# A change to a kernel

A Trainium2 kernel in raw Bass. Each change is traced through the code before it is run; then its result is given, and at the end why.

## The inputs

From the reference program:

~~~python
D_MODEL = 1024
BATCH = 1
SEQ = 256
DEPTH = 2
DEC_BATCH = 8
DEC_SEQ = 4
PAST_LEN = 1024
PAGE_SIZE = 128
N_HEADS = 8
N_KV = 2
HEAD_DIM = 64
GROUP = N_HEADS // N_KV
CMP_LEN = 32
CMP_STRIDE = 16
SEL_BLOCK = 64
N_SEL = 16
WINDOW = 512
Q_BLOCK = 128
ROPE_THETA = 10000.0
SSM_HEADS = 8
SSM_HEAD_DIM = 64
SSM_INNER = SSM_HEADS * SSM_HEAD_DIM
SSM_GROUPS = 2
SSM_STATE = 64
SSM_CONV = 4
SSM_CONV_DIM = SSM_INNER + 2 * SSM_GROUPS * SSM_STATE
SSM_CHUNK = 128
SC_DIM = 512
SC_WIDTH = 3
N_BRANCH = 3
BRANCH_DIM = 512
D_FF = 2816
N_EXPERTS = 8
TOP_K = 2
D_FF_EXPERT = 3584
N_DENSE = (DEPTH + 1) // 2
N_MOE = DEPTH // 2
EPS = 1e-6
NEG_INF = -1e30
FORCED_SCORE = 1e4
Q_DIM = N_HEADS * HEAD_DIM
KV_DIM = N_KV * HEAD_DIM
SPLITS = (Q_DIM, 6 * KV_DIM, 3 * N_HEADS, SSM_INNER, SSM_CONV_DIM, SSM_HEADS, SC_DIM, SC_DIM, SC_DIM, N_BRANCH * D_MODEL)
IN_DIM = sum(SPLITS)
kernel_name = 'nsa_ssd_shortconv_gated_hybrid_step'
~~~

The reference program's inputs, by name, type and shape:

~~~text
x_prompt: float32 [1, 256, 1024]
x_sample: float32 [8, 4, 1024]
cache_nsa_pages: float32 [2, 80, 128, 4, 2, 64]
cache_nsa_window: float32 [2, 8, 512, 2, 2, 64]
state_ssm: float32 [2, 8, 8, 64, 64]
state_ssm_conv: float32 [2, 8, 3, 768]
state_shortconv: float32 [2, 8, 2, 512]
page_table: int32 [8, 8]
norm_mix: float32 [2, 1024]
w_in: float32 [2, 1024, 7200]
q_norm: float32 [2, 64]
k_norm: float32 [2, 3, 64]
w_cmp: float32 [2, 2, 32, 64, 64]
ssm_conv_w: float32 [2, 4, 768]
ssm_conv_b: float32 [2, 768]
ssm_dt_bias: float32 [2, 8]
ssm_a_log: float32 [2, 8]
ssm_d: float32 [2, 8]
ssm_norm: float32 [2, 512]
sc_conv_w: float32 [2, 3, 512]
w_branch: float32 [2, 3, 512, 1024]
w_out: float32 [2, 1024, 1024]
norm_ffn: float32 [2, 1024]
ffn_w_gate: float32 [1, 1024, 2816]
ffn_w_up: float32 [1, 1024, 2816]
ffn_w_down: float32 [1, 2816, 1024]
moe_router: float32 [1, 1024, 8]
moe_w_gate: float32 [1, 8, 1024, 3584]
moe_w_up: float32 [1, 8, 1024, 3584]
moe_w_down: float32 [1, 8, 3584, 1024]
~~~

## The kernel

This version passes the check below. Parts that the changes do not touch are left out, as marked.

~~~python
import math
from contextlib import ExitStack
import numpy as np
import concourse.bass as bass
from concourse import mybir
D, DEPTH = 1024, 2
TP, NB, TD = 256, 8, 4
TS = NB * TD
T = TP + TS
PAST, PAGE, WIN = 1024, 128, 512
NPG = PAST // PAGE
NH, NKV, HD, GRP = 8, 2, 64, 4
STRIDE, NCS, NCP = 16, 63, 15
SEL, NMID = 64, 14
SSMI, SSMN, XBC, SC = 512, 64, 768, 512
FF, FE, NE = 2816, 3584, 8
EPS, NEG = 1e-6, -1e30
P = 128
KD = D // P
# ... lines 20 to 22 left out
MARKS = 32
# ... lines 24 to 27 left out
NQKV = 10
REST = ([("x", j) for j in range(6)] + [("z", j) for j in range(4)] + [(k, j) for j in range(4) for k in "ch"]
        + [("b", j) for j in range(4)])
NREST = len(REST)
EARLY = 3
# ... lines 33 to 36 left out
MERGE = [(br, m) for br in (0, 2, 1) for m in range(KD)]
GROUPS = [range(u, u + 2) for u in range(0, 2 * KD, 2)] + [range(u, u + 4) for u in range(2 * KD, 3 * KD, 4)]
NCMPB = 16
CPG = PAGE // STRIDE
JP = STRIDE // 2
# ... lines 42 to 49 left out
assert (MIX_BLOCKS % BPS, FFN_BLOCKS % BPS, EXP_BLOCKS % BPS, EXP_SLOTS % RING) == (0, 0, 0, 0)
MORE = (MAX_PASSES - NE) // UNROLL
# ... lines 52 to 57 stand in the diff
GU_LAST = (2, 6)
F_A = 4 * FCH
# ... lines 60 to 64 left out
def constants():
    c = {}
    eye = np.eye(P, dtype=np.float32)
# ... lines 68 to 76 stand in the diff
            rot[m + HD // 2, m] = -1.0
        else:
            rot[m - HD // 2, m] = 1.0
    c["rot"] = rot
# ... lines 81 to 95 left out
    tb, tt = np.arange(TS) // TD, np.arange(TS) % TD
# ... lines 97 to 102 left out
    same = tb[:, None] == tb[None, :]
# ... lines 104 to 119 left out
    for br in range(3):
# ... lines 121 to 141 left out
def build(nc, xT_in, consts, params, wstream, page_table, cmp_pages, slc_pages, win_kT, win_v, win_rows,
# ... lines 143 to 145 left out
    V, A = nc.vector, nc.scalar
    with ExitStack() as ctx:
# ... lines 148 to 151 left out
        xT_ = sb("xT", KD * T)
        xn_ = sb("xn", KD * T)
        tmp_ = sb("tmp", KD * T)
# ... lines 155 to 158 left out
        pages = sb("pages", 3 * 4096 + 512)
        cst = sb("cst", N_CONST)
# ... lines 161 to 167 stand in the diff
        slot_tok = sb("slot_tok", 1, i32)
        turn = sb("turn", 2)
        row_of = sb("row_of", 2 * 3, i32)
        def view(t, off, *dims):
            n = int(np.prod(dims))
            ap = t[:, off:off + n]
            if len(dims) == 2:
                ap = ap.rearrange("p (a b) -> p a b", b=dims[1])
            elif len(dims) == 3:
                ap = ap.rearrange("p (a b c) -> p a b c", b=dims[1], c=dims[2])
            elif len(dims) == 4:
                ap = ap.rearrange("p (a b c d) -> p a b c d", b=dims[1], c=dims[2], d=dims[3])
            return ap
        xT, xn, tmp = (view(t, 0, KD, T) for t in (xT_, xn_, tmp_))
        oN, oS, oC = (view(t, 0, 4, T) for t in (oN_, oS_, oC_))
# ... lines 183 to 191 left out
        qkv = ra(NQKV, T)
        vtok = ra(3, 3, P)
# ... lines 194 to 197 left out
        kvT = [(ra(HALF, NCS), ra(HALF, NCS)), (view(oC_, 0, HALF, NCS), view(oC_, HALF * NCS, HALF, NCS))]
        kcTp, vcTp = ra(NCP + 1), ra(NCP + 1)
        vcp = ra(P)
        kx = pages[:, 3 * 4096:].rearrange("p (n k j g c) -> p n k j g c", n=2, k=2, j=JP, g=NKV)
# ... lines 202 to 207 stand in the diff
        rs_ = Region(scratch)
        qbd = rs_(NB, 32)
# ... lines 210 to 261 left out
        early, late = view(reg, 0, 3, D), view(reg, 3 * D, 3, D)
# ... lines 263 to 271 left out
        cnt, runs, en1, en2, en3 = (rm(NE) for k in range(5))
        le, lei = rm(16, NE), rm(16, NE)
        tabf = rm(3 * 16)
        def C(name, rows=P):
            a, n = CONST_AT[name]
            return cst[0:rows, a:a + n]
        def PR(l, name, i=0, n=1):
            a, _ = PAR_AT[name]
            a += l * N_PAR + i
            return par[:, a:a + n]
# ... lines 282 to 286 left out
        psum = [ctx.enter_context(nc.psum_tensor(f"bank{i}", [P, 512], f32)) for i in range(8)]
        bank_full = [sem(f"bank_full{i}") for i in range(8)]
        bank_free = [sem(f"bank_free{i}") for i in range(8)]
# ... lines 290 to 297 stand in the diff
                 "oS_ready part_sum merged_ready cnt_ready pick_ready table_ready zero_ready "
                 "re_sub re_exp kv_done hp_done hs_done cc_done win_done dve_chain act_chain zeroed y_done "
                 "oC_ready hs_in kxk_ready kxv_ready xtok_ready rows_out idx_ready xrow_in turn_ready rows_ready y_rows_out early_in0 early_in1 early_in2 late_in0 late_in1 late_in2 tile_ready sT_ready rT_ready").split()
        S = {n: sem(n) for n in names}
# ... lines 302 to 305 left out
        def filled(key, it=None):
            u = use_of[key]
            n = u // 8 + 1
            return bank_full[u % 8], n if it is None else it * (MOE_USES // 8) + n
        def released(key, it=None, back=0):
            u = use_of[key]
            n = u // 8 + 1 - back * (MOE_USES // 8)
            return bank_free[u % 8], n if it is None else it * (MOE_USES // 8) + n
        def bank_of(key):
            return psum[use_of[key] % 8]
        def free(key):
            return bank_free[use_of[key] % 8]
# ... lines 318 to 353 left out
        def _(pe):
# ... lines 355 to 357 left out
            def bank(key):
                u = uses[0]
                uses[0] += 1
                use_of[key] = u
                if u >= 8:
                    pe.wait_ge(bank_free[u % 8], u // 8)
                return psum[u % 8], bank_full[u % 8]
# ... lines 365 to 376 left out
            def product(key, n, rhs, width=T, w=wblock):
                ps, done = bank(key)
                for k in range(n):
                    wb, release = w()
                    mm = nc.tensor.matmul(ps[:, 0:width], wb, rhs(k), start=(k == 0), stop=(k == n - 1))
# ... lines 382 to 403 stand in the diff
                    pe.wait_ge(S["xn_ready"], KD * 2 * l + k + 1)
                    return xn[:, k, :]
                product(("in", l, 0), KD, xn_tile)
                ps, done = bank(("smallP", l))
# ... lines 408 to 412 left out
                if l == 0:
                    pe.wait_ge(S["tables_in"], 16)
                pe.wait_ge(S["sT_ready"], l + 1)
                ps, done = bank(("small", l))
# ... lines 417 to 452 stand in the diff
                        pe.wait_ge(*fill_at[f][1:])
                    blocks_of = [2 * NPG, 2 * NPG + (2 if hf == 0 else 0)]
                    src = [pages[:, page_slot(f):page_slot(f) + 256 * n].rearrange(
                        "p (n k j g c) -> p n k j g c", n=n, k=2, j=JP, g=NKV) for f, n in zip(fills, blocks_of)]
                    for kind in range(2):
                        out = [bank(("cmp", l, hf, kind, k)) for k in range(2)]
                        if hf == 0:
                            pe.wait_ge(S[("kxk_ready", "kxv_ready")[kind]], l + 1)
# ... lines 461 to 489 left out
                pe.wait_ge(S["vcT_ready"], 3 * l + 2)
                ps, done = bank(("vcp", l))
                nc.tensor.transpose(ps[0:NCP, 0:P], vcTp[:, 0:NCP], ident).then_inc(done, 1)
                pe.wait_ge(S["vtok_ready"], l + 1)
# ... lines 494 to 508 left out
                def pair_transposes(m):
                    w, nkc = pair_width(m)
                    for g in range(NKV):
                        s = S_p[g][:, 0:GRP * w * nkc].rearrange("p (r k) -> p r k", r=GRP)
                        pe.wait_ge(S["norm_ready"], 12 * l + 2 * m + g + 1)
# ... lines 514 to 518 left out
                def pair_out(m):
                    br = PAIRS[m][1]
                    w, nkc = pair_width(m)
                    pe.wait_ge(S["pt_ready"], 6 * l + m + 1)
# ... lines 523 to 529 left out
                pe.wait_ge(S["vc_ready"], 3 * l + 1)
# ... lines 531 to 542 left out
                for hf in range(2):
                    it = 2 * l + hf
                    kcT, vcT = kvT[hf]
                    pe.wait_ge(S["vcT_ready"], 3 * l + 2 + hf)
# ... lines 547 to 558 left out
                    nc.tensor.matmul(ps[:, 0:NCS], C("group_sum"), S_c[:, 0:NCS], start=True, stop=True).then_inc(done, 1)
# ... lines 560 to 562 left out
                    pe.wait_ge(S["vc_ready"], 3 * l + 2 + hf)
# ... lines 564 to 620 left out
                def merge_gates(q):
                    for u in GROUPS[q]:
                        product(("gate", l, u), KD, lambda k: xn[:, k, :])
# ... lines 624 to 633 left out
                for c in range(NCHUNK):
                    t0, n = TILES[c]
# ... lines 636 to 645 left out
                        nc.tensor.matmul(ps[:, 0:w], C("ones", n), decay[0:n, part * 512:part * 512 + w],
                                         start=True, stop=True).then_inc(done, 1)
# ... lines 648 to 653 left out
                    nc.tensor.transpose(ps[0:n, 0:P], xbcc[:, 4, t0:t0 + n], ident).then_inc(done, 1)
# ... lines 655 to 668 left out
                    for j in range(2):
# ... lines 670 to 677 left out
                        for b in steps:
                            for g, h2 in corners:
                                gd, hg = slice(HD * g, HD * g + HD), 2 * j + h2
                                lhs = hT[gd, hg, :] if c == 1 else hs[gd, b, hg, :]
# ... lines 682 to 699 left out
                    else:
                        pe.wait_ge(S["bm_ready"], l + 1)
                        for b2 in range(NB // 2):
# ... lines 703 to 706 left out
                                                          bm[0:n, 2 * b2 + i, g * HD:(g + 1) * HD],
                                                          xtl[0:n, g * 256:(g + 1) * 256], start=True, stop=True)
# ... lines 709 to 719 stand in the diff
                for m in range(KD):
                    product(("o", l, m), KD, lambda k: merged[:, k, :])
# ... lines 722 to 730 left out
            for k in range(KD):
                pe.wait_ge(S["xn_ready"], KD * (2 * DEPTH - 1) + k + 1)
# ... lines 733 to 755 left out
                nc.tensor.matmul(ps[:, 0:NE], C("ones", n), mask[0:n, tt, :], start=(tt == 0), stop=(tt == 2))
# ... lines 757 to 759 left out
                    nc.tensor.matmul(o, C("ones")[:, 0:n], mask[:, t2, :], start=(t2 == 0), stop=False)
                mm = nc.tensor.matmul(o, C("before", n)[:, 0:n], mask[0:n, tt, :], start=(tt == 0), stop=True)
# ... lines 762 to 799 left out
            with pe.Fori(0, n_it) as it:
                for i in [it * UNROLL + n for n in range(UNROLL)]:
# ... lines 802 to 864 left out
                    for k in range(NFE):
# ... lines 866 to 873 left out
                        for q, (t, n0) in enumerate(DN_B):
                            mm = quad(psB, q, 256, he[:, k, QT * t:QT * t + QT], c0 + n0, k == 0, k == NFE - 1)
                        if k == NFE - 1:
                            mm.then_inc(doneB, 1)
                    assert at[0] == MOE_USES and slot[0] == EXP_SLOTS - 1
# ... lines 879 to 887 stand in the diff
            for s in range(RING):
                load(s, bass.ds(s, 1))
                if s == 1:
                    sp.dma_start(cst[:, FIRST_CONST:], consts[:, FIRST_CONST:]).then_inc(S["tables_in"], 16)
            known = PRE_SLOTS + RING
            def weights(a, b):
                rounds = (b - a) // RING
                if rounds > 1:
                    with sp.Fori(0, rounds) as i:
                        for j in range(RING):
                            pos = (a + j) % RING
                            sp.wait_ge(w_free[pos], i + (a + j) // RING)
                            load(pos, bass.ds(i * RING + (a + j), 1))
                    a += rounds * RING
                for s in range(a, b):
                    sp.wait_ge(w_free[s % RING], s // RING)
                    load(s % RING, bass.ds(s, 1))
            sp.wait_ge(S["ptab_in"], 16)
            at = RING
            for f in SP_FILLS:
# ... lines 908 to 912 left out
                if back_key:
                    sp.wait_ge(*filled(back_key))
                page_fill(sp, f)
            weights(at, known)
            sp.wait_ge(S["table_ready"], 1)
            n_pass = sp.value_load(passes[0:1, 32:33], min_val=NE, max_val=MAX_PASSES)
            def pass_slots(i, ex, first, last):
                for s in range(first, last):
                    pos = (PRE_SLOTS + s) % RING
                    sp.wait_ge(w_free[pos], i * (EXP_SLOTS // RING) + (PRE_SLOTS + s) // RING)
# ... lines 923 to 930 left out
            for tt, (t0, n) in enumerate(TILES):
                sp.wait_ge(S["tile_ready"], tt + 1)
                sp.dma_start(y_out[t0:t0 + n, :], res[tt][0:n, :]).then_inc(S["y_done"], 16)
            sp.wait_ge(S["y_done"], 48)
        @block.gpsimd
        def _(pool):
            pool.dma_start(ptab[0:1, :], page_table).then_inc(S["ptab_in"], 16)
            pool.wait_ge(S["ptab_in"], 16)
# ... lines 939 to 956 left out
            for l in range(DEPTH):
# ... lines 958 to 960 left out
                pool.wait_ge(S["qk_ready"], l + 1)
                pool.dma_start(kv_out[l], qkv[:, 4:10, :]).then_inc(S["kv_done"], 16)
# ... lines 963 to 983 left out
            for tt, (t0, n) in enumerate(TILES):
                pool.dma_start(tok_rows[t0:t0 + n, :], xtok[0:n, tt, :]).then_inc(S["rows_out"], 16)
# ... lines 986 to 1004 left out
        def _(act):
            chain, marks = [0], [0]
            def link(ins):
                chain[0] += 1
                ins.then_inc(S["act_chain"], 1)
                act.wait_ge(S["act_chain"], chain[0])
            def copy(out, in_):
                return A.activation(out, in_, ACT.Copy)
            def evac(key, out, cols, rows=P, name=None):
                act.wait_ge(*filled(key))
                ps = bank_of(key)
                src = ps[0:rows, 0:cols]
                if len(out.shape) == 3:
                    src = src.rearrange("p (a b) -> p a b", b=out.shape[2])
                copy(out, src).then_inc(free(key), 1)
            def evac_cmp(key, out, prompt=None):
# ... lines 1021 to 1023 left out
                if prompt is not None:
                    last = copy(prompt, ps[:, 2 * (NCS + 1) + 1:2 * (NCS + 1) + 1 + NCP])
                last.then_inc(free(key), 1)
            def signal(name):
                marks[0] += 1
# ... lines 1029 to 1054 stand in the diff
                act.wait_ge(*filled(("smallP", l)))
                copy(tmp[:, 7, :], bank_of(("smallP", l))[:, 0:T]).then_inc(free(("smallP", l)), 1)
                signal("sT_ready")
                qkv_tile(1)
                act.wait_ge(*filled(("small", l)))
                ps = bank_of(("small", l))
                copy(small[0:TS, 2, :], ps[0:TS, 64:96]).then_inc(S["small_ready"], 1)
                copy(small[:, 0:2, :], ps[:, 0:64].rearrange("p (a b) -> p a b", a=2)).then_inc(free(("small", l)), 1)
                act.wait_ge(*released(("small", l)))
                A.activation(gates[0:TS, 2, :], small[0:TS, 2, 0:24], ACT.Sigmoid)
                A.activation(gates[:, 0:2, :], small[:, 0:2, 0:24], ACT.Sigmoid).then_inc(S["gates_ready"], 1)
# ... lines 1066 to 1069 left out
                copy(gT[0:24, :], ps[0:24, 0:TS]).then_inc(free(("gT", l)), 1)
                signal("gT_ready")
                for i in range(5, 8):
                    qkv_tile(i)
# ... lines 1074 to 1095 stand in the diff
                        return
                    key = ("rest", l, i)
                    act.wait_ge(*filled(key))
                    ps = bank_of(key)
                    if kind == "x":
                        copy(xbcp[:, j, 3:3 + TP], ps[:, 0:TP])
                        copy(xbcp[:, j, 3 + TP:].rearrange("p (b k) -> p b k", b=NB)[:, :, 3:],
                             ps[:, TP:T].rearrange("p (b k) -> p b k", b=NB)).then_inc(free(key), 1)
                    elif kind == "z":
                        A.activation(oS[:, j, :], ps[:, 0:T], ACT.Silu).then_inc(free(key), 1)
                    elif kind == "c":
                        if j >= 2:
                            act.wait_ge(*released(("rest", l, REST.index(("h", j - 2)))))
# ... lines 1109 to 1115 stand in the diff
                        evac_cmp(("cmp", l, 0, kind, k), o[:, 2 * k:2 * k + 2, :], op[:, 0:NCP] if k else None)
                    signal("vcT_ready")
                evac(("vcp", l), vcp[0:NCP, :], P, NCP)
                signal("vc_ready")
                def pair_exp(m):
                    w, nkc = pair_width(m)
                    for g in range(NKV):
                        s = S_p[g][:, 0:GRP * w * nkc].rearrange("p (r k) -> p r k", r=GRP)
                        act.wait_ge(S["smax"], 12 * l + 2 * m + g + 1)
# ... lines 1125 to 1127 left out
                        e.then_inc(S["exp_ready"], 1)
# ... lines 1129 to 1144 left out
                for hf in range(2):
# ... lines 1146 to 1151 left out
                    A.activation(S_c[:, 0:NCS], S_c[:, 0:NCS], ACT.Exp, bias=smx[:, 0:1], accum_out=ssm[:, 0:1]).then_inc(S["sc_exp"], 1)
# ... lines 1153 to 1167 left out
                A.activation(ea, PR(l, "a_log", 0, NH), ACT.Exp).then_inc(S["ea_ready"], 1)
                act.wait_ge(S["spa"], l + 1)
                A.activation(sp_e, sp_e, ACT.Exp, scale=-1.0).then_inc(S["sp_exp"], 1)
                def sigmoid(q):
                    for u in GROUPS[q]:
# ... lines 1173 to 1179 left out
                        A.activation(gate_buffer(u), bank_of(key)[:, 0:T], ACT.Sigmoid).then_inc(free(key), 1)
# ... lines 1181 to 1183 left out
                A.activation(xbcc, xbcc, ACT.Silu).then_inc(S["xbcc_ready"], 1)
                sigmoid(2)
                for c in range(NCHUNK):
# ... lines 1187 to 1192 left out
                    A.activation(tail[0:n, :], tail[0:n, :], ACT.Exp).then_inc(S["tl_ready"], 1)
                    act.wait_ge(S["seg_ready"], cc + 1)
                    A.activation(eB[:, 0:w], eB[:, 0:w], ACT.Exp).then_inc(S["eb_ready"], 1)
                    A.activation(decay[0:n, 0:w], decay[0:n, 0:w], ACT.Exp).then_inc(S["dec_exp"], 1)
                    evac(("btok", cc), btok[0:n, :], P, n)
                    signal("btok_ready")
                    sigmoid(2 * c + 3)
                act.wait_ge(S["y_ready"], l + 1)
                A.activation(tmp[:, 0:4, :], oS, ACT.Square).then_inc(S["ysq_ready"], 1)
# ... lines 1202 to 1208 stand in the diff
                act.wait_ge(S["hp_done"], 16 * (l + 1))
                rms(l, 1)
                if l == 0:
                    for f in range(NFD):
# ... lines 1213 to 1216 left out
                        A.activation(gs_[:, f % 2, :], ps[:, 0:T], ACT.Silu).then_inc(free(("fg", f)), 1)
            act.wait_ge(S["re_sub"], 1)
            A.activation(re, re, ACT.Exp).then_inc(S["re_exp"], 1)
# ... lines 1220 to 1226 left out
            def take(key, out, rows, cols, it):
# ... lines 1228 to 1232 left out
                copy(out, src).then_inc(free(key), 1)
# ... lines 1234 to 1242 left out
            with act.Fori(0, n_it) as it:
                for i in [it * UNROLL + n for n in range(UNROLL)]:
                    def silu(r, cols):
# ... lines 1246 to 1251 left out
                        A.activation(sg[:, r % 3, 0:cols], bank_of(key)[:, 0:cols], ACT.Silu).then_inc(free(key), 1)
# ... lines 1253 to 1274 left out
                    copy(yS[0:QT, 512:D], ps[CAP:P, 0:512]).then_inc(free(("dn", 0)), 1)
# ... lines 1276 to 1279 left out
        def _(dve):
            chain, marks = [0], [0]
            def link(ins):
                chain[0] += 1
                ins.then_inc(S["dve_chain"], 1)
                dve.wait_ge(S["dve_chain"], chain[0])
            def signal(name):
# ... lines 1287 to 1320 stand in the diff
                        for n in range(2):
                            last = V.tensor_copy(kx[HD * p2:HD * p2 + HD, n, 0, :, g, :],
                                                 qkv[HD * g:HD * g + HD, 4, n * P:n * P + P].rearrange("p (c j q) -> p q j c", q=2, j=JP)[:, p2])
                last.then_inc(S["kxk_ready"], 1)
                def pair_softmax(m):
# ... lines 1326 to 1334 left out
                    for g in range(NKV):
# ... lines 1336 to 1345 left out
                        V.tensor_reduce(mx[:, g, :], s, AX.X, ALU.max, negate=True).then_inc(S["smax"], 1)
                def pair_norm(m):
# ... lines 1348 to 1350 left out
                    dve.wait_ge(S["gates_ready"], l + 1)
                    for g in range(NKV):
                        s = S_p[g][:, 0:GRP * w].rearrange("p (r k) -> p r k", r=GRP)
                        dve.wait_ge(S["exp_ready"], 12 * l + 2 * m + g + 1)
                        link(V.reciprocal(rsum, ssum[:, g, :]))
                        gate = gates[:, qt, g * 12:(g + 1) * 12].rearrange("p (r k) -> p r k", k=3)[:, :, br]
# ... lines 1357 to 1359 left out
                        V.tensor_tensor(s, s, bc(coef, 2, w), ALU.mult).then_inc(S["norm_ready"], 1)
# ... lines 1361 to 1370 left out
                def rest(i):
                    kind, j = REST[i]
                    if kind != "h":
                        return
                    key = ("rest", l, i)
                    dve.wait_ge(*released(("rest", l, i - 1)))
                    dve.wait_ge(*filled(key))
                    ps = bank_of(key)
                    V.tensor_tensor(chp[:, j, 2:2 + TP], ps[:, 0:TP], scc[:, j % 2, 0:TP], ALU.mult)
                    V.tensor_tensor(chp[:, j, 2 + TP:].rearrange("p (b k) -> p b k", b=NB)[:, :, 2:],
                                    ps[:, TP:T].rearrange("p (b k) -> p b k", b=NB),
                                    scc[:, j % 2, TP:T].rearrange("p (b k) -> p b k", b=NB), ALU.mult)\
                        .then_inc(free(key), 1)
# ... lines 1384 to 1408 left out
                for hf in range(2):
# ... lines 1410 to 1462 left out
                    for g in range(NKV):
                        gd = slice(HD * g, HD * g + HD)
                        acc = [osam[gd, k, :].rearrange("p (b r t) -> p b r t", b=HALF, r=GRP) for k in range(2)]
                        for br in range(3):
# ... lines 1467 to 1477 left out
                            if br == 2:
                                t0 = TP + 16 * hf
# ... lines 1480 to 1523 left out
                def merge(q):
                    for u in GROUPS[q]:
                        m = MERGE[u][1]
                        gate = gate_buffer(u)
                        dve.wait_ge(*released(("gate", l, u)))
# ... lines 1529 to 1531 left out
                        V.tensor_tensor(dst, ps[:, 0:T], gate, ALU.mult).then_inc(free(("proj", l, u)), 1)
                        if u >= KD:
# ... lines 1534 to 1538 left out
                            V.tensor_tensor(merged[:, m, :], merged[:, m, :], gate, ALU.add).then_inc(S["part_sum"], 1)
# ... lines 1540 to 1547 left out
                for c in range(NCHUNK):
                    t0, n = TILES[c]
# ... lines 1550 to 1625 left out
                    else:
# ... lines 1627 to 1637 left out
                            V.tensor_tensor(hv, hv, ps[:, 0:512].rearrange("p (b h d) -> p b h d", b=2, h=GRP), ALU.add)\
                                .then_inc(free(("hsd", l, b2)), 1)
# ... lines 1640 to 1649 stand in the diff
                dve.wait_ge(S["hs_done"], 16 * (l + 1))
                dve.wait_ge(S["hp_done"], 16 * (l + 1))
                signal("merged_ready")
                for m in range(KD):
                    dve.wait_ge(*filled(("o", l, m)))
                    ps = bank_of(("o", l, m))
                    V.tensor_tensor(xT[:, m, :], xT[:, m, :], ps[:, 0:T], ALU.add).then_inc(free(("o", l, m)), 1)
                dve.wait_ge(*released(("o", l, KD - 1)))
                rms(l, 1, "norm_ffn")
                if l == 0:
# ... lines 1660 to 1665 left out
                    for m in range(KD):
                        dve.wait_ge(*filled(("fd", m)))
                        ps = bank_of(("fd", m))
                        V.tensor_tensor(xT[:, m, :], xT[:, m, :], ps[:, 0:T], ALU.add).then_inc(free(("fd", m)), 1)
# ... lines 1670 to 1788 left out
def weight_stream(a):
    out = np.empty((N_SLOTS * BPS, P, P), np.float32)
    at = 0
    def put(b):
        nonlocal at
        b = b.reshape(-1, P, P)
        out[at:at + len(b)] = b
        at += len(b)
    for l in range(DEPTH):
# ... lines 1798 to 1805 left out
        rest = [blocks(kinds[kind][:, j * P:(j + 1) * P]) for kind, j in REST]
        put(np.stack(rest[:EARLY]))
        put(cm)
        put(np.stack(rest[EARLY:EARLY + CMP1_RESTS]))
        put(cm)
        put(np.stack(rest[EARLY + CMP1_RESTS:]))
# ... lines 1812 to 1822 stand in the diff
            put(blocks(a["ffn_w_down"][0]))
# ... lines 1824 to 1832 left out
def layer_params(a):
    out = np.zeros((P, DEPTH, N_PAR), np.float32)
    def put(l, name, v):
        at, n = PAR_AT[name]
        out[:, l, at:at + n] = v.reshape(P, n)
    for l in range(DEPTH):
# ... lines 1839 to 1847 left out
        put(l, "dt_bias", np.tile(a["ssm_dt_bias"][l], (P, 1)))
        put(l, "a_log", np.tile(a["ssm_a_log"][l], (P, 1)))
# ... lines 1850 to 1856 left out
def kernel(**inputs):
# ... lines 1858 to 1902 left out
    rows = kv[:, :, 0:2].reshape(DEPTH, T, 4, NKV, HD)
# ... lines 1904 to 1917 left out
    return tuple(np.ascontiguousarray(v) for v in (
        y[:TP].reshape(1, TP, D), y[TP:].reshape(NB, TD, D), nsa_p, nsa_s, win_p, win_s, ssm_p, ssm_s,
        conv_p, conv_s, sc_p, sc_s))
~~~

## The check

Each version is built for the chip and then run in the instruction-level simulator with its race detector on. The run must end, and the outputs must be finite and agree with the reference within bounds. A version can fail by a data race, a semaphore race, a deadlock, NaN or inf, wrong values, a read of memory that it has not written, or a refusal by the build. The simulator fills memory that was never written with NaN and refuses most reads of bytes that still belong to an earlier tile. The race detector takes semaphore waits and drains, with what follows from them, as order. Queue order serves between TensorE's matmuls and transposes, except in the row-tile case below; on another engine it does not order a compute instruction's write after an earlier compute instruction's read, whatever the distance. It also counts as data races, when nothing orders them, two engines on one PSUM bank and 32-partition quadrant, reads included; two matmuls from different row tiles of one tiling mode into one bank and quadrant; and two Pool instructions in which different Q7 cores both read or both write the same 16 partitions, the cores being counted from each operand's start partition. A wait on an engine's compute instruction covers its earlier compute instructions. Most reads of SBUF or PSUM bytes last written under another tensor's name are refused, padding included.

## Change 1, to the kernel above

~~~diff
--- before.py
+++ after.py
@@ -52,6 +52,7 @@
 TILES = [(0, 128), (128, 128), (256, 32)]
 NCHUNK = 3
 QT = 32
+TQ = T // 4
 FCH = 4 * P
 GU_A = [[(0, 0), (1, 0), (2, 0), (0, 1)], [(1, 1), (2, 1), (0, 2), (1, 2)], [(2, 2), (0, 3), (1, 3), (2, 3)]]
 GU_B = [[(0, 4), (1, 4), (2, 4), (0, 5)], [(1, 5), (2, 5), (0, 6), (1, 6)]]
@@ -68,9 +69,13 @@
     i = np.arange(P)
     c["eps"] = np.full((P, 1), EPS, np.float32)
     c["zero"] = np.zeros((P, 1), np.float32)
+    sp = np.zeros((P, 4, P), np.float32)
+    for r in range(4):
+        sp[QT * r, r, 0:HD] = sp[QT * r + QT // 2, r, HD:] = 1
+    c["spread"] = sp.reshape(P, -1)
+    c["ones"] = np.ones((P, P), np.float32)
     c["ident"] = eye
-    c["ones"] = np.ones((P, P), np.float32)
-    c["head_ones"] = (i[:, None] // HD == i[None, :] // HD).astype(np.float32)
+    c["head_ones"] = (i[:, None] // HD == np.arange(QT)[None, :] // (QT // 2)).astype(np.float32)
     rot = np.zeros((P, P), np.float32)
     for m in range(P):
         if m % HD < HD // 2:
@@ -161,7 +166,7 @@
         par = sb("par", DEPTH * N_PAR)
         std = sb("std", T)
         mark = sb("mark", 2 * MARKS)
-        REG = 12100
+        REG = 11600
         reg = sb("phase_region", REG)
         ptab = sb("ptab", NB * NPG, i32)
         passes = sb("passes", 3 * 16, i32)
@@ -202,6 +207,8 @@
         mx, ssum, rsum, coef = ra(2, GRP), ra(2, GRP), ra(GRP), ra(GRP)
         scratch = ra.at
         rq = view(reg, scratch, 7, T)
+        qk_std = view(reg, scratch + 7 * T, 7 * TQ)
+        std_q = std[:, 0:TQ]
         rp = Region(scratch)
         S_p = [rp(1024), rp(1024)]
         PT_p = [rp(2, 4 * P), rp(2, 4 * P)]
@@ -290,8 +297,8 @@
         w_full = [sem(f"w_full{i}") for i in range(RING)]
         w_free = [sem(f"w_free{i}") for i in range(RING)]
         pg_full = [sem(f"pg_full{i}") for i in range(6)]
-        names = ("const_in tables_in x_in ptab_in sq_ready xn_ready x_ready small_ready gates_ready qkv_ready qksq_ready "
-                 "qk_normed qk_ready vtok_ready vcT_ready vc_ready smax exp_ready norm_ready pt_ready "
+        names = ("const_in par_in tables_in x_in0 x_in1 ptab_in sq_ready xn_ready x_ready small_ready gates_ready qkv_ready qksq_ready "
+                 "inv_ready qkinv_ready rot_cos qk_ready vtok_ready vcT_ready vc_ready smax exp_ready norm_ready pt_ready "
                  "qbd_ready scmax sc_exp pc_ready ptc_ready ssmax ss_exp pts_ready orow_ready gT_ready attn_done "
                  "st_in xbcc_raw xbcc_ready cols_ready spa sp_exp ea_ready dD_ready eb_ready seg_ready dec_exp "
                  "dec_ready tl_sub tl_ready cp_ready xdt_ready btok_ready h_ready bm_ready y_ready ysq_ready "
@@ -382,22 +389,31 @@
                     if release is not None:
                         mm.then_inc(release, 1)
                 mm.then_inc(done, 1)
-            def column_sum(key, n, lhs, rhs):
+            def strip_sums(key, n, lhs, rhs):
                 ps, done = bank(key)
                 for k in range(n):
-                    mm = nc.tensor.matmul(ps[:, 0:T], lhs, rhs(k), start=(k == 0), stop=(k == n - 1))
+                    x = rhs(k)
+                    for r in range(4):
+                        mm = nc.tensor.matmul(ps[QT * r:QT * r + QT, 0:TQ], lhs, x[:, TQ * r:TQ * r + TQ],
+                                              start=(k == 0), stop=(k == n - 1))
+                mm.then_inc(done, 1)
+            def spread(key, x):
+                ps, done = bank(key)
+                for r in range(4):
+                    mm = nc.tensor.matmul(ps[:, TQ * r:TQ * r + TQ], C("spread")[:, P * r:P * r + P], x, start=True, stop=True)
                 mm.then_inc(done, 1)
             def rms_sum(l, which):
-                ps, done = bank(("ss", l, which))
-                for k in range(KD):
+                def square(k):
                     pe.wait_ge(S["sq_ready"], KD * (2 * l + which) + k + 1)
-                    mm = nc.tensor.matmul(ps[:, 0:T], C("ones"), tmp[:, k, :], start=(k == 0), stop=(k == KD - 1))
-                mm.then_inc(done, 1)
+                    return tmp[:, k, :]
+                strip_sums(("ss", l, which), KD, C("ones")[:, 0:QT], square)
+                pe.wait_ge(S["inv_ready"], 3 * l + 2 * which + 1)
+                spread(("ssb", l, which), std_q)
             def normed_tile(k):
                 pe.wait_ge(S["xn_ready"], KD + k + 1)
                 return xn[:, k, :]
             ident = C("ident")
-            pe.wait_ge(S["const_in"], 32)
+            pe.wait_ge(S["const_in"], 16)
             for l in range(DEPTH):
                 rms_sum(l, 0)
                 def xn_tile(k):
@@ -417,36 +433,48 @@
                 for tt, (t0, n) in enumerate(TILES):
                     mm = nc.tensor.matmul(ps[0:n, 32 * tt:32 * tt + 32], tmp[:, 7, t0:t0 + n], C("stack"), start=True, stop=True)
                 mm.then_inc(done, 1)
+                def rotate(i):
+                    pe.wait_ge(*released(("in", l, i)))
+                    ps, done = bank(("rot", l, i))
+                    nc.tensor.matmul(ps[:, 0:T], C("rot"), qkv[:, i, :], start=True, stop=True).then_inc(done, 1)
                 for i in range(2, 5):
                     product(("in", l, i), KD, lambda k: xn[:, k, :])
+                    rotate(i - 2)
                 pe.wait_ge(S["gates_ready"], l + 1)
                 ps, done = bank(("gT", l))
                 nc.tensor.transpose(ps[0:24, 0:TS], gates[0:TS, 2, :], C("ident", TS)[:, 0:TS]).then_inc(done, 1)
                 for i in range(5, 8):
                     product(("in", l, i), KD, lambda k: xn[:, k, :])
+                    rotate(i - 2)
                 pe.wait_ge(S["gT_ready"], l + 1)
                 ps, done = bank(("gB", l))
                 for j in range(12):
                     mm = nc.tensor.matmul(ps[:, j * TS:(j + 1) * TS], C("gate_sel", 24)[:, j * P:(j + 1) * P],
                                           gT[0:24, :], start=True, stop=True)
                 mm.then_inc(done, 1)
-                for i in range(8, NQKV):
-                    product(("in", l, i), KD, lambda k: xn[:, k, :])
+                product(("in", l, 8), KD, lambda k: xn[:, k, :])
+                rotate(6)
+                ps, done = bank(("qkss", l))
                 for i in range(7):
                     pe.wait_ge(S["qksq_ready"], 7 * l + i + 1)
-                    column_sum(("qkss", l, i), 1, C("head_ones"), lambda k: tmp[:, i, :])
+                    for r in range(4):
+                        mm = nc.tensor.matmul(ps[QT * r:QT * r + QT, TQ * i:TQ * i + TQ], C("head_ones"),
+                                              tmp[:, i, TQ * r:TQ * r + TQ], start=True, stop=True)
+                mm.then_inc(done, 1)
+                product(("in", l, 9), KD, lambda k: xn[:, k, :])
+                def rest(i):
+                    product(("rest", l, i), KD, lambda k: xn[:, k, :])
+                rest(0)
                 pe.wait_ge(S["qkv_ready"], l + 1)
                 for tt, (t0, n) in enumerate(TILES):
                     ps, done = bank(("vt", l, tt))
                     for br in range(3):
                         mm = nc.tensor.transpose(ps[0:n, br * P:(br + 1) * P], qkv[:, 7 + br, t0:t0 + n], ident)
                     mm.then_inc(done, 1)
-                def rest(i):
-                    product(("rest", l, i), KD, lambda k: xn[:, k, :])
-                rest(0)
-                for i in range(7):
-                    pe.wait_ge(S["qk_normed"], 7 * l + i + 1)
-                    column_sum(("rot", l, i), 1, C("rot"), lambda k: qkv[:, i, :])
+                pe.wait_ge(S["qkinv_ready"], l + 1)
+                for r in range(4):
+                    ps, done = bank(("qkb", l, r))
+                    nc.tensor.matmul(ps[:, 0:7 * TQ], C("spread")[:, P * r:P * r + P], qk_std, start=True, stop=True).then_inc(done, 1)
                 def compress(hf):
                     fills = [(l, hf, "cmp0"), (l, hf, "cmp1")]
                     for f in fills:
@@ -709,11 +737,16 @@
                             mm.then_inc(done, 1)
                 merge_gates(8)
                 pe.wait_ge(S["ysq_ready"], l + 1)
-                column_sum(("yss", l), 4, C("ones"), lambda k: tmp[:, k, :])
+                strip_sums(("yss", l), 4, C("ones")[:, 0:QT], lambda k: tmp[:, k, :])
+                product(("gate", l, GROUPS[9][0]), KD, lambda k: xn[:, k, :])
+                pe.wait_ge(S["inv_ready"], 3 * l + 2)
+                spread(("yb", l), std_q)
+                product(("gate", l, GROUPS[9][1]), KD, lambda k: xn[:, k, :])
                 pe.wait_ge(S["oS_ready"], l + 1)
                 for u in GROUPS[8]:
                     product(("proj", l, u), 4, lambda k: oS[:, k, :])
-                merge_gates(9)
+                for u in GROUPS[9][2:]:
+                    product(("gate", l, u), KD, lambda k: xn[:, k, :])
                 for u in GROUPS[9]:
                     product(("proj", l, u), 4, lambda k: oS[:, k, :])
                 pe.wait_ge(S["merged_ready"], l + 1)
@@ -879,9 +912,10 @@
                     assert use_of[("xe", 2)] == base + MOE_USES - 1
         @block.sync
         def _(sp):
-            sp.dma_start(xT_[:, :], xT_in).then_inc(S["x_in"], 16)
             sp.dma_start(cst[:, 0:FIRST_CONST], consts[:, 0:FIRST_CONST]).then_inc(S["const_in"], 16)
-            sp.dma_start(par[:, :], params).then_inc(S["const_in"], 16)
+            for n in range(2):
+                sp.dma_start(xT_[:, n * 4 * T:(n + 1) * 4 * T], xT_in[:, n * 4 * T:(n + 1) * 4 * T]).then_inc(S[("x_in0", "x_in1")[n]], 16)
+            sp.dma_start(par[:, :], params).then_inc(S["par_in"], 16)
             def load(pos, index):
                 sp.dma_start(wring[:, pos * SLOTF:(pos + 1) * SLOTF],
                              wstream[index, :, :].rearrange("a p n -> (a p) n")).then_inc(w_full[pos], 16)
@@ -1029,26 +1063,32 @@
                 k = marks[0] % MARKS
                 A.activation(mark[0:1, k:k + 1], eps[0:1, :], ACT.Copy).then_inc(S[name], 1)
             eps = C("eps")
-            act.wait_ge(S["const_in"], 32)
-            act.wait_ge(S["x_in"], 16)
             act.wait_ge(S["zeroed"], 1)
+            A.activation(mark[0:1, 0:1], std[0:1, 0:1], ACT.Square)
+            act.wait_ge(S["const_in"], 16)
+            act.wait_ge(S["x_in0"], 16)
             def rms(l, which):
                 for k in range(KD):
                     if which:
                         act.wait_ge(*released(("o", l, k)))
                     elif l:
                         act.wait_ge(*released(("fd", k)))
+                    elif k == 4:
+                        act.wait_ge(S["x_in1"], 16)
                     A.activation(tmp[:, k, :], xT[:, k, :], ACT.Square).then_inc(S["sq_ready"], 1)
                 act.wait_ge(*filled(("ss", l, which)))
                 ps = bank_of(("ss", l, which))
-                A.activation(std[:, :], ps[:, 0:T], ACT.Sqrt, bias=eps, scale=1.0 / D).then_inc(free(("ss", l, which)), 1)
+                A.activation(std_q, ps[:, 0:TQ], ACT.Sqrt, bias=eps, scale=1.0 / D).then_inc(free(("ss", l, which)), 1)
             for l in range(DEPTH):
                 rms(l, 0)
                 def qkv_tile(i):
-                    evac(("in", l, i), qkv[:, i, :], T)
-                    if 1 <= i <= 7:
-                        act.wait_ge(*released(("in", l, i - 1)))
-                        A.activation(tmp[:, i - 1, :], qkv[:, i - 1, :], ACT.Square).then_inc(S["qksq_ready"], 1)
+                    if i >= 7:
+                        evac(("in", l, i), qkv[:, i, :], T)
+                        return
+                    act.wait_ge(*filled(("in", l, i)))
+                    ps = bank_of(("in", l, i))
+                    A.activation(tmp[:, i, :], ps[:, 0:T], ACT.Square).then_inc(S["qksq_ready"], 1)
+                    A.activation(qkv[:, i, :], ps[:, 0:T], ACT.Copy, scale=PR(l, "qk_norm", i)).then_inc(free(("in", l, i)), 1)
                 if l:
                     act.wait_ge(S["kv_done"], 16 * l)
                 qkv_tile(0)
@@ -1074,22 +1114,13 @@
                 act.wait_ge(*filled(("gB", l)))
                 ps = bank_of(("gB", l))
                 copy(gB.rearrange("p a b c -> p (a b c)"), ps[:, 0:384]).then_inc(free(("gB", l)), 1)
-                for i in range(8, NQKV):
-                    qkv_tile(i)
+                qkv_tile(8)
+                act.wait_ge(*filled(("qkss", l)))
+                ps = bank_of(("qkss", l))
+                A.activation(qk_std, ps[:, 0:7 * TQ], ACT.Sqrt, bias=eps, scale=1.0 / HD)\
+                    .then_inc(free(("qkss", l)), 1)
+                qkv_tile(9)
                 signal("qkv_ready")
-                for i in range(7):
-                    act.wait_ge(*filled(("qkss", l, i)))
-                    ps = bank_of(("qkss", l, i))
-                    A.activation(rq[:, i, :], ps[:, 0:T], ACT.Sqrt, bias=eps, scale=1.0 / HD).then_inc(free(("qkss", l, i)), 1)
-                for tt, (t0, n) in enumerate(TILES):
-                    evac(("vt", l, tt), vtok[0:n, tt, :, :], 3 * P, n)
-                signal("vtok_ready")
-                for p2 in range(2):
-                    for g in range(NKV):
-                        for n in range(2):
-                            last = copy(kx[HD * p2:HD * p2 + HD, n, 1, :, g, :],
-                                        qkv[HD * g:HD * g + HD, 7, n * P:n * P + P].rearrange("p (c j q) -> p q j c", q=2, j=JP)[:, p2])
-                last.then_inc(S["kxv_ready"], 1)
                 def rest(i):
                     kind, j = REST[i]
                     if kind == "h":
@@ -1109,7 +1140,17 @@
                         copy(scc[:, j % 2, :], ps[:, 0:T]).then_inc(free(key), 1)
                     else:
                         copy(oC[:, j, :], ps[:, 0:T]).then_inc(free(key), 1)
-                for i in range(EARLY):
+                rest(0)
+                for tt, (t0, n) in enumerate(TILES):
+                    evac(("vt", l, tt), vtok[0:n, tt, :, :], 3 * P, n)
+                signal("vtok_ready")
+                for p2 in range(2):
+                    for g in range(NKV):
+                        for n in range(2):
+                            last = copy(kx[HD * p2:HD * p2 + HD, n, 1, :, g, :],
+                                        qkv[HD * g:HD * g + HD, 7, n * P:n * P + P].rearrange("p (c j q) -> p q j c", q=2, j=JP)[:, p2])
+                last.then_inc(S["kxv_ready"], 1)
+                for i in range(1, EARLY):
                     rest(i)
                 for kind, (o, op) in enumerate(((kvT[0][0], kcTp), (kvT[0][1], vcTp))):
                     for k in range(2):
@@ -1202,7 +1243,7 @@
                 act.wait_ge(*filled(("yss", l)))
                 act.wait_ge(S["cc_done"], 32 * (l + 1))
                 ps = bank_of(("yss", l))
-                A.activation(std[:, :], ps[:, 0:T], ACT.Sqrt, bias=eps, scale=1.0 / SSMI).then_inc(free(("yss", l)), 1)
+                A.activation(std_q, ps[:, 0:TQ], ACT.Sqrt, bias=eps, scale=1.0 / SSMI).then_inc(free(("yss", l)), 1)
                 sigmoid(8)
                 sigmoid(9)
                 act.wait_ge(S["hs_done"], 16 * (l + 1))
@@ -1287,34 +1328,46 @@
                 marks[0] += 1
                 k = MARKS + marks[0] % MARKS
                 V.memset(mark[0:1, k:k + 1], 0.0).then_inc(S[name], 1)
+            def give_back(key):
+                marks[0] += 1
+                k = MARKS + marks[0] % MARKS
+                V.memset(mark[0:1, k:k + 1], 0.0).then_inc(free(key), 1)
             V.memset(std[:, :], 0.0)
             V.memset(gates, 0.0)
             V.memset(small, 0.0).then_inc(S["zeroed"], 1)
-            dve.wait_ge(S["const_in"], 32)
-            dve.wait_ge(S["x_in"], 16)
+            dve.wait_ge(S["par_in"], 16)
             def rms(l, which, w):
                 dve.wait_ge(*released(("ss", l, which)))
-                link(V.reciprocal(std[:, :], std[:, :]))
+                V.reciprocal(std_q, std_q).then_inc(S["inv_ready"], 1)
+                dve.wait_ge(*filled(("ssb", l, which)))
+                ps = bank_of(("ssb", l, which))
                 for k in range(KD):
-                    V.scalar_tensor_tensor(xn[:, k, :], xT[:, k, :], PR(l, w, k), std[:, :], ALU.mult, ALU.mult)\
+                    V.scalar_tensor_tensor(xn[:, k, :], xT[:, k, :], PR(l, w, k), ps[:, 0:T], ALU.mult, ALU.mult)\
                         .then_inc(S["xn_ready"], 1)
                 dve.wait_ge(S["xn_ready"], KD * (2 * l + which + 1))
+                give_back(("ssb", l, which))
             for l in range(DEPTH):
                 rms(l, 0, "norm_mix")
                 if l == 0:
                     dve.wait_ge(S["tables_in"], 16)
                 for i in range(7):
-                    dve.wait_ge(*released(("qkss", l, i)))
-                    link(V.reciprocal(rq[:, i, :], rq[:, i, :]))
-                    V.scalar_tensor_tensor(qkv[:, i, :], qkv[:, i, :], PR(l, "qk_norm", i), rq[:, i, :], ALU.mult, ALU.mult)\
-                        .then_inc(S["qk_normed"], 1)
-                for i in range(7):
                     dve.wait_ge(*filled(("rot", l, i)))
                     ps = bank_of(("rot", l, i))
                     V.tensor_tensor(rq[:, i, :], ps[:, 0:T], C("sin"), ALU.mult).then_inc(free(("rot", l, i)), 1)
-                    link(V.tensor_tensor(qkv[:, i, :], qkv[:, i, :], C("cos"), ALU.mult))
+                    V.tensor_tensor(qkv[:, i, :], qkv[:, i, :], C("cos"), ALU.mult).then_inc(S["rot_cos"], 1)
+                    dve.wait_ge(*released(("rot", l, i)))
+                    dve.wait_ge(S["rot_cos"], 7 * l + i + 1)
                     last = V.tensor_tensor(qkv[:, i, :], qkv[:, i, :], rq[:, i, :], ALU.add)
-                last.then_inc(S["qk_ready"], 1)
+                link(last)
+                dve.wait_ge(*released(("qkss", l)))
+                V.reciprocal(qk_std, qk_std).then_inc(S["qkinv_ready"], 1)
+                for r in range(4):
+                    q = qkv[:, 0:7, TQ * r:TQ * r + TQ]
+                    dve.wait_ge(*filled(("qkb", l, r)))
+                    ps = bank_of(("qkb", l, r))
+                    V.tensor_tensor(q, q, ps[:, 0:7 * TQ].rearrange("p (i c) -> p i c", i=7), ALU.mult).then_inc(free(("qkb", l, r)), 1)
+                dve.wait_ge(*released(("qkb", l, 3)))
+                signal("qk_ready")
                 dve.wait_ge(S["qk_ready"], l + 1)
                 for p2 in range(2):
                     for g in range(NKV):
@@ -1640,10 +1693,14 @@
                         dve.wait_ge(*released(("hsd", l, 3)))
                 V.tensor_tensor(oS, oS, xbcc[:, 0:4, :], ALU.mult).then_inc(S["y_ready"], 1)
                 dve.wait_ge(*released(("yss", l)))
-                link(V.reciprocal(std[:, :], std[:, :]))
+                V.reciprocal(std_q, std_q).then_inc(S["inv_ready"], 1)
+                dve.wait_ge(*filled(("yb", l)))
+                ps = bank_of(("yb", l))
                 for j in range(4):
-                    last = V.scalar_tensor_tensor(oS[:, j, :], oS[:, j, :], PR(l, "ssm_norm", j), std[:, :], ALU.mult, ALU.mult)
+                    last = V.scalar_tensor_tensor(oS[:, j, :], oS[:, j, :], PR(l, "ssm_norm", j), ps[:, 0:T], ALU.mult, ALU.mult)
                 last.then_inc(S["oS_ready"], 1)
+                dve.wait_ge(S["oS_ready"], l + 1)
+                give_back(("yb", l))
                 merge(8)
                 merge(9)
                 dve.wait_ge(S["part_sum"], 2 * KD * (l + 1))
@@ -1812,11 +1869,12 @@
         mg = blocks(w[:, 4128:]).reshape(3, KD, KD, P, P)
         wb = a["w_branch"][l]
         br = np.stack([blocks(wb[0][head_tiles(np.arange(512))]), blocks(wb[1]), blocks(wb[2])])
-        for group in GROUPS:
-            for u in group:
-                put(mg[MERGE[u][0], MERGE[u][1]])
-            for u in group:
-                put(br[MERGE[u][0], MERGE[u][1]])
+        order = [(w3, u) for group in GROUPS[:8] for w3 in (mg, br) for u in group]
+        late = list(GROUPS[8]) + list(GROUPS[9])
+        order += [(mg, u) for u in late[0:6]] + [(br, u) for u in late[0:4]]
+        order += [(mg, u) for u in late[6:8]] + [(br, u) for u in late[4:8]]
+        for w3, u in order:
+            put(w3[MERGE[u][0], MERGE[u][1]])
         put(blocks(a["w_out"][l]))
         if l == 0:
             put(np.stack([blocks(a["ffn_w_gate"][0]), blocks(a["ffn_w_up"][0])], 1))
~~~

### Trace

1. Hunks in order.
 - `TQ = T // 4` = 72.
 - Constants: adds "spread" [128, 512], moves "ones" before "ident", cuts "head_ones" to [128, 32].
 - `REG` 12100 to 11600.
 - Adds `qk_std` at `scratch + 7*T` and `std_q = std[:, 0:72]`.
 - Semaphores: `x_in` and `qk_normed` go; `par_in`, `x_in0`, `x_in1`, `inv_ready`, `qkinv_ready`, `rot_cos` come.
 - TensorE: `strip_sums`, `spread`, `rotate`; keys ssb, one qkss, qkb 0..3, yb; gates 20 and 21 pulled ahead of proj 16..19.
 - Sync: split x load. ScalarE: early Square, new `qkv_tile`, one Sqrt for qk, rest(0) before vt.
 - VectorE: `give_back`, PSUM scale in rms, rotation before norm, qkb products, yb.
 - Host: weight order of the last two groups.

2. Spread arithmetic. `sp[QT * r, r, 0:HD]` and `sp[QT * r + QT // 2, r, HD:]` are 1, so output rows 0..63 take x[32r] and rows 64..127 take x[32r+16]. With `C("ones")[:, 0:QT]` all 32 rows of strip r hold the sum of columns 72r..72r+71. With the new head_ones, strip rows 0..15 hold head 0 and 16..31 head 1. Rows 0, 32, 64, 96 and 16, 48, 80, 112 match. All 128 rows of `std_q` are written and positive through eps, so 0 times them stays finite. Values close.

3. PSUM bits. In `strip_sums` four accumulation groups share one bank, with outputs at partitions 0, 32, 64, 96. The Trainium skill's PSUM page makes the zero region bank by quadrant, so start at k=0 for r=1 leaves strip 0 alone. K is 128 each time, hence one row tile. In qkss, i=0..6 at columns 72i ends at 504, under 512. Each matmul is start and stop alone, so clearing bits loses no data. Closed.

4. Is `std_q` raced? ScalarE writes it, releasing ss. VectorE waits `released(("ss"...))`, inverts, increments `inv_ready`; TensorE waits and reads. Counts per layer: rms 0 gives 3l+1, yss gives 3l+2, rms 1 gives 3l+3; waits are `3*l + 2*which + 1` = 3l+1 or 3l+3, and 3l+2. The next ScalarE write waits filled(yss), a later TensorE instruction than the ssb read. Closed by `act.wait_ge(*filled(("yss", l)))`.

5. Inputs. ScalarE waits x_in0, and x_in1 at k=4 only for l=0, which=0: tiles 0..3 are columns 0..1151, the first half. VectorE no longer waits for x; it reads xT after released(ss), which follows all eight Squares. ScalarE never waits `par_in`, yet `scale=PR(l, "qk_norm", i)` reads par. Chain: VectorE waits par_in, increments xn_ready, TensorE waits it for in 0, ScalarE waits filled(in 0). Ordered.
 TensorE reads rot and head_ones only after `pe.wait_ge(S["tables_in"], 16)`. "spread" and "ones" must lie below FIRST_CONST, whose definition is left out; the old kernel read "ones" after const_in alone, and "spread" now precedes "ones". A boundary placed after "ones" covers both.

6. Early `A.activation(mark[0:1, 0:1], std[0:1, 0:1], ACT.Square)` follows `zeroed`, so std is written. The later ScalarE write of `std_q` is a write after its own read; filled(ss) rests on sq_ready 8, from later ScalarE instructions, which cover it. Its default bias is not printed.

7. qkv tiles. ScalarE squares PSUM into tmp[:, i], then scales by the weight into qkv and frees. `rotate(i)` waits released(in i). tmp 0..6 was last read by the ss matmuls, passed by filled(ss); the small product reads tmp 7 only. Rotation of w·x followed by the per-head inverse equals the old order, since the inverse is constant within a head and column. The ScalarE page allows a [128,1] scale pointer.
 VectorE multiplies qkv by cos only after filled(rot i), so TensorE's read is over. The add waits `released(rot)` and `rot_cos` 7l+i+1: for i=0, 1; i=3, 4; i=6, 7. `link(last)` covers all adds before the qkb products.

8. `rq` is now written early by VectorE, at rot 0. In layer 1 the region held earlier-phase data. filled(rot 0) covers TensorE; it waited released(in 0), covering ScalarE; VectorE's own accesses are covered by its xn_ready wait. State output DMAs hp_done and hs_done were waited on in layer 0.
 `qk_std` spans scratch+2016..2519. S_p and PT_p take 2048+2048 floats from the same scratch during attention, so nothing carried from here through attention lies there. VectorE passes filled(qkb 3) before those buffers begin. Net SBUF is cst +416 and reg −500 floats. Whether every phase fits in 11600 depends on left-out region lines; attention's extent past scratch is untouched.

9. Does `qk_ready` still cover tiles 8 and 9 for the Pool DMA of `qkv[:, 4:10, :]`? The Sqrt of qkss is now before `qkv_tile(9)`, so released(qkss) does not cover tile 9. But TensorE waits `qkv_ready` before vt and qkb, and VectorE waits filled(qkb r) before signalling. Tile 9 is covered by that route. Closed.

10. Deadlock in the qkv part. Uses run in2, rot0, in3, rot1, in4, rot2, gT, in5, rot3, in6, rot4, in7, rot5, gB, in8, rot6, qkss, in9, rest0, vt0..2, qkb0..3. ScalarE serves tiles 2..4, gT, tiles 5..7, gB, tile 8, qkss, tile 9, rest0, vt in that order. rotate(6) needs tile 6, served before gB. qksq 7 comes from tile 6. VectorE drains rot in order and needs only TensorE and tables_in. qkb needs qkinv_ready, after rot 6 and qkss. No cycle.

11. Give-backs. ssb is read eight times; VectorE waits xn_ready 8, 16, 24, 32 then frees with a memset. yb waits oS_ready l+1. One increment per use. Each product takes one PSUM input, xT or oS being in SBUF: legal. The qkb product pairs [128, 7, 72] with 504 columns viewed as 7 by 72.

12. Tail. Number g16..g19 as 0..3, yss 4, g20 5, yb 6, g21 7, p16..p19 8..11, g22 12, g23 13, p20..p23 14..17. Use 7 needs the last state bank, which VectorE drains before `y_ready`. p16 needs g16: sigmoid(8), after the yss Sqrt. g23 needs g20: sigmoid(9), at worst after merge(8), which needs p16..p19, already issued. p20 needs yb, freed before merge(8). p22 needs p16, merged. No cycle.
 Weights: GROUPS[8] = 16..19, GROUPS[9] = 20..23. Stream: mg 16..21, br 16..19, mg 22..23, br 20..23, exactly TensorE's order. Groups 0..7 keep theirs.

13. Bank uses grow by 1 per layer (−7 +1 +4 +3). `filled` and `released` take u//8 from the recorded use and the MoE part counts from base, so a shift is absorbed in the printed lines.

14. Weighing: no printed line fails. The riskiest new access is Pool's read of tile 9, closed by `pe.wait_ge(S["qkv_ready"], l + 1)` ahead of qkb; next is the weight pointer on ScalarE, closed through xn_ready. What remains rests on left-out lines, FIRST_CONST and the region sizes, and on the default bias. The forecast is a pass.

Verdict before the run: it passes the check (chance of passing: 82 in 100).

### Result

The version passed the check. It also gave the right result on a Trainium2 chip.

## Why change 1 passed

A near version failed with a data race:

~~~text
PsumBankConflict: PSUM bank conflict (core 0): PE WRITE(bank1) and the earlier PE WRITE(bank1) both use PSUM bank 1, partitions 0-31, and nothing orders them: the earlier instruction is PE instruction #33 and engine PE is only synchronized with PE instructions through #32. PSUM collision: two Tensor Engine matmuls from different row tiles (stationary operands at SBUF partitions 0 and 32, tiling mode 32x128) write the same PSUM bank quadrant (partitions 0-127 and 0-127) without ordering. The PE array runs different row tiles of one tiling mode concurrently; on trn2 this is NRT error 1004 (PSUM_COLLISION) at 4 or more fp32 columns per matmul and silently wrong sums at 1-2 columns.
[cut]
~~~

From that version to this one (the hunks that bear on the fault; 10 others are left out):

~~~diff
--- before.py
+++ after.py
@@ -70,5 +70,8 @@
     c["eps"] = np.full((P, 1), EPS, np.float32)
     c["zero"] = np.zeros((P, 1), np.float32)
-    c["spread"] = ((i[:, None] % QT == 0) & (i[None, :] < HD) | (i[:, None] % QT == QT // 2) & (i[None, :] >= HD)).astype(np.float32)
+    sp = np.zeros((P, 4, P), np.float32)
+    for r in range(4):
+        sp[QT * r, r, 0:HD] = sp[QT * r + QT // 2, r, HD:] = 1
+    c["spread"] = sp.reshape(P, -1)
     c["ones"] = np.ones((P, P), np.float32)
     c["ident"] = eye
@@ -398,6 +401,5 @@
                 ps, done = bank(key)
                 for r in range(4):
-                    rows = slice(QT * r, QT * r + QT)
-                    mm = nc.tensor.matmul(ps[:, TQ * r:TQ * r + TQ], C("spread")[rows, :], x[rows, :], start=True, stop=True)
+                    mm = nc.tensor.matmul(ps[:, TQ * r:TQ * r + TQ], C("spread")[:, P * r:P * r + P], x, start=True, stop=True)
                 mm.then_inc(done, 1)
             def rms_sum(l, which):
@@ -464,10 +473,7 @@
                     mm.then_inc(done, 1)
                 pe.wait_ge(S["qkinv_ready"], l + 1)
-                for i in range(7):
-                    spread(("qkb", l, i), qk_std[:, i, :])
-                for i in range(7):
-                    pe.wait_ge(*released(("qkb", l, i)))
-                    ps, done = bank(("rot", l, i))
-                    nc.tensor.matmul(ps[:, 0:T], C("rot"), qkv[:, i, :], start=True, stop=True).then_inc(done, 1)
+                for r in range(4):
+                    ps, done = bank(("qkb", l, r))
+                    nc.tensor.matmul(ps[:, 0:7 * TQ], C("spread")[:, P * r:P * r + P], qk_std, start=True, stop=True).then_inc(done, 1)
                 def compress(hf):
                     fills = [(l, hf, "cmp0"), (l, hf, "cmp1")]
~~~

The place most easily broken is the broadcast in `spread`: four matmuls write 72-column pieces of one PSUM bank, with no wait between them. They are legal because each contracts all 128 partitions. The line is `nc.tensor.matmul(ps[:, TQ * r:TQ * r + TQ], C("spread")[:, P * r:P * r + P], x, start=True, stop=True)`, so stationary and moving operands both start at partition 0. Strip r is chosen by zeros in the constant, through `sp[QT * r, r, 0:HD]`, not by a partition slice.

The near version used `C("spread")[rows, :]` and `x[rows, :]`, so r=0 and r=1 had stationary operands at partitions 0 and 32. The message names exactly those partitions, mode 32x128 and bank 1. The key is likely `("ssb", 0, 0)`, the use right after `("ss", 0, 0)`. Disjoint columns did not help.

The rule comes from the check's text, the message and the Trainium skill's PSUM page: different row tiles of one tiling mode may not write one bank and quadrant unordered. `strip_sums` also shares a bank, but its outputs start at partitions 0, 32, 64 and 96 with K=128, so its tiles differ in column only. In `qkss` likewise. Each `qkb` bank takes a single full-height matmul. The extra rows multiplied by zero are finite, since every row of `std_q` and `qk_std` is written.

The trace in hindsight. The forecast was right. Steps 2 and 3 come nearest to the deciding point: step 3 rules out row tiles for `strip_sums` (for `qkss` it argues only the columns and the bits), and step 2 shows that multiplying the unused rows by zero is harmless. Neither states that the four matmuls of `spread` stay in one row tile, which is where the near version failed; step 14 ranks Pool's read of tile 9 and the weight pointer as riskiest instead. The pass settles, for this check, the doubts resting on left-out lines, `FIRST_CONST` in step 5 and the region size in step 8, and the doubt about the default bias in step 6. The chip run gave the right result too.

To carry over. When a change broadcasts from 32-partition strips into one PSUM bank, check the start partition and height of each matmul's stationary operand: unordered matmuls from different row tiles of one tiling mode conflict in a shared quadrant there even at disjoint columns, while full 128-row operands with zeros in the constant do not.
